# A change to a kernel

A Trainium2 kernel in raw Bass. Each change is traced through the code before it is run; then its result is given, and at the end why.

## The inputs

From the reference program:

~~~python
D_MODEL = 1024
BATCH = 1
SEQ = 256
DEPTH = 1
FOURIER_GROUPS = 4
FOURIER_GROUP_DIM = 128
D_FOURIER = FOURIER_GROUPS * FOURIER_GROUP_DIM
D_CONV = D_MODEL
CONV_WIDTH = 3
N_BRANCHES = 2
D_IN_PROJ = D_FOURIER + 3 * D_CONV + N_BRANCHES * D_MODEL
N_EXPERTS = 16
EC_CAPACITY = 2
D_EXPERT = 2048
N_MOD = 6
RMS_EPS = 1e-6
HEAD_DIM = 64
NSA_HEADS = 8
NSA_KV_GROUPS = 2
NSA_HPG = NSA_HEADS // NSA_KV_GROUPS
NSA_WIDTH = NSA_HEADS * HEAD_DIM
NSA_KV_WIDTH = NSA_KV_GROUPS * HEAD_DIM
CMP_LEN = 32
CMP_STRIDE = 16
CMP_HIDDEN = 2 * HEAD_DIM
SLC_BLOCK = 64
SLC_TOPN = 16
WINDOW = 512
MOBA_HEADS = 8
MOBA_WIDTH = MOBA_HEADS * HEAD_DIM
MOBA_BLOCK = 256
MOBA_TOPK = 3
TOTAL_HEADS = NSA_HEADS + MOBA_HEADS
Q_CHUNK = 32
COL_WIDTHS = (NSA_WIDTH, 6 * NSA_KV_WIDTH, 3 * NSA_HEADS, NSA_WIDTH, 3 * MOBA_WIDTH, MOBA_WIDTH, 2 * D_MODEL)
IN_COLS = NSA_WIDTH + 6 * NSA_KV_WIDTH + 3 * NSA_HEADS + NSA_WIDTH + 3 * MOBA_WIDTH + MOBA_WIDTH + 2 * D_MODEL
DEPTH_3 = 2
def setup_inputs(seed=0):
    out = dict(first_inputs(seed))
    for name, value in second_inputs(seed + 1).items():
        if name != "x":
            out[name + "_2"] = value
    for name, value in third_inputs(seed + 2).items():
        if name != "x":
            out[name + "_3"] = value
    return out
def setup_inputs(seed=0):
    import zlib
    import numpy as np
    out = dict(_drawn_inputs(seed))
    spreads = {}
    factors = {'g_norm_mix': 3.807,
     'b_gate': 8.0,
     'g_norm_moe': 5.534,
     'b_router': 8.0,
     'cmp_pe_k_2': 8.0,
     'na_rpb_3': 6.211,
     'diff_lambda_3': 6.296,
     'diff_subln_3': 2.78,
     'mla_q_norm_3': 8.0,
     'mla_kv_norm_3': 8.0}
    for name, (base, spread) in spreads.items():
        noise = np.random.default_rng([zlib.crc32(name.encode()), seed]).standard_normal(out[name].shape)
        drawn = base * np.exp(spread * noise) if base else spread * noise
        out[name] = __import__('jax').numpy.asarray(drawn.astype(out[name].dtype))
    for name, factor in factors.items():
        out[name] = (out[name] * factor).astype(out[name].dtype)
    return out
~~~

## The kernel

This version passes the check below. Parts that the changes do not touch are left out, as marked.

~~~python
import math
from contextlib import ExitStack
import numpy as np
import concourse.bass as bass
from concourse import mybir
ALU = mybir.AluOpType
ACT = mybir.ActivationFunctionType
AX_X = mybir.AxisListType.X
F32 = mybir.dt.float32
F32R = mybir.dt.float32r
P = 128
T = 256
TT = T // P
D = 1024
# ... lines 15 to 22 left out
BIG = 1e30
NHEAD = 16
HD = 64
NCMP = (T - 32) // 16 + 1
DFF = ((8 * D + 3 * 256 - 1) // (3 * 256)) * 256
FT = DFF // P
LAYERS = 2
# ... lines 30 to 32 left out
GRID_W, NA_ROWS, NA_COLS = 64, 8, 16
NA_SPAN = T // GRID_W
REL = 2 * T
NAREL = 2 * GRID_W
# ... lines 37 to 43 left out
def build_constants():
# ... lines 45 to 58 left out
    c["nawin"] = np.tile(np.where(out, BIG, 0.0), (2, NA_SPAN))
# ... lines 60 to 67 left out
    mult = sum(((np.abs(rel) <= w // 2) & (rel % d == 0)).astype(np.int64) for w, d in NDIL)
    add = np.zeros((P, REL))
# ... lines 70 to 72 left out
    at, pos = {}, 0
    for n in names:
        at[n] = (pos, c[n].shape[1])
# ... lines 76 to 83 left out
    return kept, at, dft, np.concatenate([tri, slots], axis=1).astype(np.float32), \
        np.concatenate([hot, add], axis=1).astype(np.float32)
def slope(i):
    return float(np.float32(2.0 ** (-8.0 * (i + 1) / NHEAD)))
def names(prefix, n):
    return [f"{prefix}{i}" for i in range(n)]
PIECES = (names("ada", 12) + names("n1_", 4) + names("uf", 2) + names("dfta", 4) + names("dftb", 2)
# ... lines 91 to 98 stand in the diff
LP = (names("n4_", 4) + ["qa0", "ka0", "va0", "qb0", "kb0", "vb0", "qc0", "kc0", "vc0", "cq", "ckv", "kr", "cqT", "ckvT"]
      + names("uq", 2) + names("ukv", 2) + names("qm", 2) + names("km", 2) + names("mix", 4) + names("wo3_", 4)
      + names("n5_", 4) + names("gu", 22) + names("down", 4))
# ... lines 102 to 118 left out
NJ3 = len(JOBS3)
# ... lines 120 to 163 left out
CH3 += [(f"dn{i}", L3AT[f"dn{i // 2}"], 2, D, 0, D, 2 * D * (i % 2), f"dn{i}") for i in range(11)]
assert len(CH3) % 2 == 0
C1AT, C2AT, C3AT = ({c[0]: i for i, c in enumerate(ch)} for ch in (CH1, CH2, CH3))
# ... lines 167 to 173 stand in the diff
for _i, _n in enumerate(_tail):
    PLAN2.append(("piece", _n))
    PLAN2 += [("job", j) for j in range(len(JOBS2) * _i // len(_tail), len(JOBS2) * (_i + 1) // len(_tail))]
def program(nc, a, cst_at, out):
    with ExitStack() as ctx:
        def sb(name, cols, parts=P):
            return ctx.enter_context(nc.sbuf_tensor(name, [parts, cols], F32))[:, :]
        def sem(name):
            return ctx.enter_context(nc.semaphore(name))
        def dram(name, shape):
            return nc.dram_tensor(name, shape, F32, kind="Internal").ap()
        def twice(name, cols):
            with nc.sbuf_tensor(name, [P, cols], F32) as t:
                t = t[:, :]
            return t, ctx.enter_context(nc.sbuf_tensor(name + "_r", [P, cols], F32R))[:, :]
        ring, ring_r = twice("ring", RINGM * SLOT)
        x = sb("x", TT * D).rearrange("p (t d) -> p t d", t=TT)
        xR = ctx.enter_context(nc.sbuf_tensor("xR", [P, 2 * KT * T], F32R))[:, :].rearrange("p (c k t) -> p c k t", c=2, k=KT)
# ... lines 192 to 197 left out
        psum = ctx.enter_context(nc.psum_tensor("psum", [P, 8, 512], F32))[:, :, :]
        def K(name):
            o, n = cst_at[name]
            return cst[:, o:o + n]
        def R(at, kt, c=2):
            return arena_r[:, at:at + c * kt * T].rearrange("p (c k t) -> p c k t", c=c, k=kt)
        ident, ones = K("ident"), K("ones")
# ... lines 205 to 270 left out
        zA = p2(D).rearrange("p (t n) -> p t n", t=TT)
        p2.at = 3 * D
# ... lines 273 to 278 left out
        hk = p2(64).rearrange("p (c n) -> p c n", c=2)
        kcT = p2(32)
        vcn = p2(2 * HD).rearrange("p (g n) -> p g n", g=2)
        vs = p2(TT * P).rearrange("p (t n) -> p t n", t=TT)
        vw = p2(TT * P).rearrange("p (t n) -> p t n", t=TT)
# ... lines 284 to 291 left out
        mBT = p2(KT * T).rearrange("p (k t) -> p k t", k=KT)
        xn3 = mAT.rearrange("p k t -> p (k t)").rearrange("p (t d) -> p t d", t=TT)
# ... lines 294 to 301 stand in the diff
        p3.at = 3 * D
        qk = p3(12 * T).rearrange("p (k t) -> p k t", k=12)
        mixR = R(3 * D, KT)
# ... lines 305 to 315 left out
        mix = p3(TT * D).rearrange("p (t d) -> p t d", t=TT)
        rp_ = mt2[:, 0:512]
        rp = rp_.rearrange("p (c t h n) -> p c t h n", c=4, t=TT, h=4)
        hsq = rp_.rearrange("p (t h n) -> p t h n", t=TT, h=4)
        rk = mt2[:, 512:512 + 4 * TT * 16].rearrange("p (c t n) -> p c t n", c=4, t=TT)
        pbuf3 = p3(2 * T).rearrange("p (b n) -> p b n", b=2)
        act_end = 3 * D + 2 * FT * T
        assert p3.at <= act_end
# ... lines 324 to 332 stand in the diff
            _p[0] += n
            assert _p[0] <= 512
            return stat[:, _p[0] - n:_p[0]]
        neghalf = small(2)
        mod = small(48)
        Am, Bm, Af, Bf = small(8), small(8), small(8), small(8)
# ... lines 339 to 345 stand in the diff
        subg = small(LAYERS * HD).rearrange("p (l n) -> p l n", l=LAYERS)
        hstat = small(16)
# ... lines 348 to 354 stand in the diff
        na_rep = dram("na_rep", (LAYERS * 4 * 7, GRID_W * NAREL))
        w_ready = [sem(f"w_ready{i}") for i in range(RING)]
# ... lines 357 to 385 left out
        w3_dn = sem("w3_dn")
        n3_sq, n3_ms, n3_rstd, n3_xn = (sem(n) for n in ("n3_sq", "n3_ms", "n3_rstd", "n3_xn"))
# ... lines 388 to 394 stand in the diff
        y_out = sem("y_out")
        act_done = sem("act_done")
        k_s, k_min, k_exp, k_t, k_p, k_o, k_done = (sem(n) for n in ("k_s", "k_min", "k_exp", "k_t", "k_p", "k_o", "k_done"))
        in_post = sem("in_post")
        kb_done, gn_done, m_done, y_done, x4_done = (sem(n) for n in ("kb_done", "gn_done", "m_done", "y_done", "x4_done"))
        j_s, j_min, j_exp, j_t, j_p, j_o, j_done = (sem(n) for n in ("j_s", "j_min", "j_exp", "j_t", "j_p", "j_o", "j_done"))
# ... lines 401 to 405 left out
        def chunk(blk, c):
            _, n, kt, width, c0, cols, at, _ = (CH1, CH2, CH3)[blk][c]
            lo = (n % RING) * SLOT + at
            w, low = (t[:, lo:lo + kt * width].rearrange("p (k c) -> p k c", k=kt)[:, :, c0:c0 + cols]
                      for t in (ring, ring_r))
            h0 = RING * SLOT + (c % 2) * 2048
            high = ring_r[:, h0:h0 + kt * cols].rearrange("p (k c) -> p k c", k=kt)
# ... lines 413 to 426 left out
        def bank_free(eng, i, l=None):
            if i >= 4:
                if l is None:
                    eng.wait_ge(g_free[i % 4], i // 4)
                else:
                    eng.wait_ge(g3_free[i % 4], l * (LPN // 4) + i // 4)
        def taken(eng, *idx, l=None):
            for i in idx:
                if l is None:
                    eng.wait_ge(g_free[i % 4], i // 4 + 1)
                else:
                    eng.wait_ge(g3_free[i % 4], l * (LPN // 4) + (i // 4 + 1))
        def G(i):
            return psum[:, i % 4, :]
# ... lines 441 to 454 left out
            def ahead(self, c):
                n = len((CH1, CH2, CH3)[self.blk])
                while self.next <= min(c + 2, n - 1):
                    self.split(self.next)
                    self.next += 1
        class High(Splitter):
            def split(self, c):
# ... lines 462 to 471 left out
                w, high, _ = chunk(blk, c)
                for k in halves(blk, c):
                    nc.scalar.copy(high[:, k, :], w[:, k, :]).then_inc(c_high[blk], 1)
        class Low(Splitter):
            def split(self, c):
                blk, l = self.blk, self.l
                w, high, low = chunk(blk, c)
                base = 0 if l is None else l * (2 * len(CH3))
                for i, k in enumerate(halves(blk, c)):
                    self.eng.wait_ge(c_high[blk], base + (2 * c + i + 1))
                    nc.vector.tensor_tensor(low[:, k, :], w[:, k, :], high[:, k, :].bitcast(F32),
                                            ALU.subtract).then_inc(c_low[blk], 1)
        def job3(j, l):
            kind, h, c, t = JOBS3[j]
            qs = slice(t * P, t * P + P)
            if kind == "mla":
                return dict(q=qmT[0:96, h, qs], k=kmT[0:96, h, :], widths=[P] * TT, bias=None,
                            v=[vd[:, i, h * HD:h * HD + HD] for i in range(TT)],
                            out=mix[:, t, 768 + h * HD:832 + h * HD], coef=None, first=True)
            b = ("na", "diff", "dil").index(kind)
            lo, n = (HD * (h % 2), HD) if kind != "diff" else (HD * (h % 2) + 32 * c, 32)
            bias = nab[:, h, t, :] if kind == "na" else t5b[:, h + 4 * (kind == "dil"), t, :]
            return dict(q=qk[lo:lo + n, 4 * b + h // 2, qs], k=qk[lo:lo + n, 4 * b + 2 + h // 2, :], widths=[P] * TT,
                        bias=bias, v=[v3[:, b, i, h * HD:h * HD + HD] for i in range(TT)],
                        out=mix[:, t, 256 * b + h * HD:256 * b + h * HD + HD],
                        coef=lamneg[:, bass.ds(l, 1)] if c else None, first=c == 0)
        def job2(j):
            br, h, t = JOBS2[j]
            lo = HD * (h % 2)
            g = h // 4
            qs = slice(t * P, t * P + P)
            part_ = slice(lo, lo + HD)
            out_ = (oB if br == "moba" else oA)[:, t, h * HD:h * HD + HD]
            dist = K("dist")[:, 0:P] if t == 0 else K("dist")[:, P:P + T]
            nk = P * (t + 1)
            if br == "cmp":
                return dict(q=qaT[part_, h // 2, qs], k=kcT[part_, g * NCMP:(g + 1) * NCMP], widths=[NCMP],
                            dist=K("cmpdist")[:, 16 * t:16 * t + NCMP], slope=slope(2 * h),
                            v=[vcn[0:NCMP, g, :]], out=out_, coef=gn[:, t, h:h + 1], first=True)
            if br == "moba":
                return dict(q=qbT[part_, h // 2, qs], k=kbT[part_, h // 2, 0:nk], widths=[P] * (t + 1), dist=dist,
                            slope=slope(2 * h + 1), v=[vbn[:, i, h * HD:h * HD + HD] for i in range(t + 1)],
                            out=out_, coef=None, first=True)
            kk, vv, i = (ksT, vs, 1) if br == "slc" else (kwT, vw, 2)
            return dict(q=qaT[part_, h // 2, qs], k=kk[part_, g, 0:nk], widths=[P] * (t + 1), dist=dist,
                        slope=slope(2 * h), v=[vv[:, u, g * HD:g * HD + HD] for u in range(t + 1)],
                        out=out_, coef=gn[:, t, 8 * i + h:8 * i + h + 1], first=False)
# ... lines 519 to 673 left out
        def _(pool):
# ... lines 675 to 678 left out
            nc.gpsimd.memset(halfs, -0.5).then_inc(consts_set, 1)
            def rstd_of(k):
                pool.wait_ge(n_sq, 2 * k + 2)
                nc.gpsimd.tensor_scalar(rstd, ssq, 1.0 / D, EPS, ALU.mult, ALU.add).then_inc(n_ms, 1)
# ... lines 683 to 685 left out
                nc.gpsimd.tensor_tensor(rstd, rstd, neghalf, ALU.pow).then_inc(n_rstd, 1)
# ... lines 687 to 697 left out
            pool.dma_start(na_rep.rearrange("r (q n) -> r q n", q=GRID_W),
                           na_row.unsqueeze(1).broadcast_to([56, GRID_W, NAREL])).then_inc(rel_na, 16)
            pool.wait_ge(rel_st, 16)
            pool.dma_start(t5_rep[:, 0:P * REL].rearrange("r (q n) -> r q n", q=P),
                           t5_row.unsqueeze(1).broadcast_to([8, P, REL])).then_inc(rel_rep, 16)
# ... lines 703 to 707 left out
            nc.gpsimd.memset(acc.rearrange("p t d -> p (t d)"), 0.0).then_inc(e_acc, 1)
            rstd_of(2)
# ... lines 710 to 741 stand in the diff
                for t in range(TT):
                    nc.scalar.activation(xn[:, t, :], src[:, t, :], ACT.Square,
                                         accum_out=ssq[:, t:t + 1]).then_inc(sq, 1)
            act.wait_ge(v_cols, 1)
            act.wait_ge(consts_set, 2)
            nc.scalar.activation(csil[:, :, 0:1], vec1[:, 64:72].unsqueeze(2), ACT.Silu).then_inc(c_act, 1)
# ... lines 748 to 750 left out
            nc.scalar.activation(lamexp, lamsum, ACT.Exp).then_inc(lam_e, 1)
            for u in range(12):
# ... lines 753 to 756 left out
                nc.scalar.copy(part[:, u % 2, :], G(i)).then_inc(g_free[i % 4], 1)
            high = High(act, 0)
# ... lines 759 to 765 left out
            for g in range(4):
                i = AT[f"dfta{g}"]
                piece(act, i)
                nc.scalar.copy(Bcs[:, g, :], G(i)).then_inc(g_free[i % 4], 1)
# ... lines 770 to 778 left out
            for b, (nm, dstT) in enumerate((("ga", gaT), ("gb", gbT))):
                for h in range(4):
# ... lines 781 to 783 left out
                    for m in range(2):
                        k = 2 * h + m
                        o = nc.scalar.activation(dstT[:, k, :], G(i)[:, m * T:m * T + T], ACT.Sigmoid,
                                                 bias=vec1[:, 96 + 8 * b + k:97 + 8 * b + k])
# ... lines 788 to 795 left out
            for h in range(4):
                i = AT[f"h2n{h}"]
                piece(act, i)
                nc.scalar.copy(h2n[:, h // 2, 512 * (h % 2):512 * (h % 2) + 512], G(i)).then_inc(g_free[i % 4], 1)
# ... lines 800 to 803 left out
            with act.Fori(0, NE) as e:
                act.wait_ge(e_unit, e * UPE + 4)
                nc.scalar.activation(sil, psum[:, 0, :], ACT.Silu).then_inc(e_sil, 1)
                act.wait_ge(e_hTp, e + 1)
                nc.scalar.copy(hT.rearrange("p s n -> p (s n)"), psum[:, 3, :]).then_inc(e_hT, 1)
                act.wait_ge(e_unit, e * UPE + UPE)
                nc.scalar.copy(ysb, psum[:, 2, 0:T]).then_inc(e_y, 1)
# ... lines 811 to 814 left out
            high = High(act, 1)
            high.ahead(-1)
            def take(name, d, func=ACT.Copy, scale=1.0, src=None, l=None):
                i = AT[name] if l is None else LAT[name]
                piece(act, i, l)
                src = G(i) if src is None else src(G(i))
                free = g_free if l is None else g3_free
                return nc.scalar.activation(d, src, func, scale=scale).then_inc(free[i % 4], 1)
            def two(g):
# ... lines 824 to 829 left out
            high.ahead(C2AT["ksvs"])
            take("vs", vs, src=lambda g: two(g[:, 0:2 * P]))
            high.ahead(C2AT["kwvw"])
# ... lines 833 to 849 stand in the diff
                act.wait_ge(turned, base + (j + 1))
                if j >= 2:
# ... lines 852 to 869 stand in the diff
                elif n[:2] == "kb":
                    take(n, kbT[:, 2 * h:2 * h + 2, :], src=two)
                elif n[:2] == "vb":
# ... lines 873 to 879 stand in the diff
                        high.ahead(C2AT[f"{nm}{h}"])
            for h in range(4):
                high.ahead(C2AT[f"wo2_{h}"])
# ... lines 883 to 885 left out
            Q = {"qa0": (0, -SC), "ka0": (2, 1.0), "qb0": (4, -((HD // 2) ** -0.5)), "kb0": (6, 1.0), "qc0": (8, -SC),
                 "kc0": (10, 1.0)}
            with act.Fori(0, LAYERS) as l:
                act.wait_ge(x4_done, l + 1)
                squares(mix, sq=n3_sq)
                high = High(act, 2, l)
# ... lines 892 to 900 stand in the diff
                        high.ahead(C3AT[c])
                    if n in Q:
                        at, sc = Q[n]
# ... lines 904 to 910 left out
                    elif n == "kr":
                        take(n, krn, src=lambda g: two(g[:, 0:64]), l=l)
                        nc.scalar.drain()
                        for t in range(TT):
                            nc.scalar.activation(cqT[:, t, :], cqn[:, t, :], ACT.Square,
                                                 accum_out=hstat[:, t:t + 1]).then_inc(h_sq, 1)
                            nc.scalar.activation(ckvT[:, 0, t * P:t * P + P], ckvn[:, t, :], ACT.Square,
                                                 accum_out=hstat[:, 2 + t:3 + t]).then_inc(h_sq, 1)
# ... lines 919 to 922 left out
                    elif n[:3] == "ukv":
# ... lines 924 to 928 left out
                        nc.scalar.copy(vd[:, t, :].rearrange("p (h n) -> p h n", h=4),
                                       g[:, :, 1, :]).then_inc(g3_free[i % 4], 1)
# ... lines 931 to 937 stand in the diff
                squares(mix, sq=n3_sq)
                for i in range(11):
# ... lines 940 to 946 left out
            act.wait_ge(x4_done, LAYERS + 1)
            squares(mix, sq=n3_sq)
        @block.tensor
        def _(pe):
            def mm(o, l, r, s=True, e=True):
                return nc.tensor.matmul(o, l, r, start=s, stop=e)
# ... lines 953 to 981 left out
            def rows3(i, blk, name, xs, l=None, c0=0, width=256):
                wh, wl = split_ready(blk, name, l)
                kt = wh.shape[1]
                bank_free(pe, i, l)
                for t in range(TT):
                    ts = slice(t * P, t * P + P)
                    o = product(G(i)[:, t * width:(t + 1) * width],
                                [((xs[0][:, k, ts], xs[1][:, k, ts]),
                                  (wh[:, k, c0:c0 + width], wl[:, k, c0:c0 + width]), k == 0, k == kt - 1)
                                 for k in range(kt)])
                return ready(o, l)
# ... lines 993 to 1165 left out
            cols3(AT["kc"], 1, "kc", xs)
            cols3(AT["ks"], 1, "ksvs", xs, ms=1)
            rows3(AT["vs"], 1, "ksvs", xs, c0=P, width=P)
# ... lines 1169 to 1174 stand in the diff
            pe.wait_ge(kb_done, 1)
            for c in range(2):
                w = W(U2AT["w1"], 16, P, 2048 * c)
# ... lines 1178 to 1183 stand in the diff
            w = slot(U2AT["kvwg"])[:, KT * 280:KT * 280 + 3 * HD]
            mm(G(i)[:, 0:2 * NCMP], w[:, 0:P], hk[:, 0, 0:2 * NCMP]).then_inc(g_ready, 1)
            i = AT["vcn"]
# ... lines 1187 to 1189 left out
            o.then_inc(g_ready, 1)
            def scores(j, J, s_, m_, base=0):
# ... lines 1192 to 1213 stand in the diff
            for kind, n in PLAN2:
                if kind == "job":
# ... lines 1216 to 1230 stand in the diff
                bank_free(pe, i)
                src = (oA, oB)[h // 2]
# ... lines 1233 to 1246 left out
            with pe.Fori(0, LAYERS) as l:
                def unit3(n):
                    pe.wait_ge(w3_ready[n % RING], landed3(n, l))
                def W3(n, kt, c, at=0):
                    return slot(n)[:, at:at + kt * c].rearrange("p (k c) -> p k c", k=kt)
# ... lines 1252 to 1258 stand in the diff
                    if kind == "job":
                        br = JOBS3[n][0]
                        if br not in done:
                            done.add(br)
                            need = {"na": ("qa0", "ka0", "va0"), "diff": ("qb0", "kb0", "vb0"),
# ... lines 1264 to 1273 stand in the diff
                        (rows3 if n[0] == "v" or n == "cq" else cols3)(i, 2, n, xs, l)
                    elif n == "ckv":
# ... lines 1276 to 1299 left out
                    else:
                        pe.wait_ge(rope_q if n[0] == "q" else rope_k, l + 1)
                        bank_free(pe, i, l)
                        for m in range(2):
                            for t in range(TT):
# ... lines 1305 to 1313 stand in the diff
                for h in range(4):
                    rows3(LAT[f"wo3_{h}"], 2, f"wo3_{h}", (mixR[:, 0], mixR[:, 1]), l)
# ... lines 1316 to 1336 left out
        def _(dve):
            v = nc.vector
            xs = (xR[:, 0], xR[:, 1])
# ... lines 1340 to 1535 left out
            v.tensor_tensor(x, x, acc, ALU.add).then_inc(x2_done, 1)
# ... lines 1537 to 1541 left out
            low = Low(dve, 1)
# ... lines 1543 to 1570 left out
            doubled("ks", ksT)
            low.ahead(C2AT["ksvs"])
# ... lines 1573 to 1622 stand in the diff
            v.tensor_tensor(oA, oA, zA, ALU.mult)
            v.tensor_tensor(oB, oB, zB, ALU.mult).then_inc(y_done, 1)
# ... lines 1625 to 1628 left out
            for q in range(2):
                for nm, gate in (("wa", mAT), ("wb", mBT)):
                    for h in (2 * q, 2 * q + 1):
# ... lines 1632 to 1637 left out
                        if nm == "wb":
# ... lines 1639 to 1642 left out
                            parts(temp(h), xs, slice(2 * h, 2 * h + 2)).then_inc(m_done, 1)
# ... lines 1644 to 1646 left out
            dve.wait_ge(n_rstd, 5)
            for t in range(TT):
# ... lines 1649 to 1654 stand in the diff
                v.drain()
                v.tensor_copy(Am, vec2[:, bass.ds(l * KT + 8, KT)])
# ... lines 1657 to 1660 left out
                def normed3(need):
                    dve.wait_ge(n3_rstd, need)
                    for t in range(TT):
                        o = v.tensor_scalar(mix[:, t, :], x[:, t, :], rstd[:, t:t + 1], None, ALU.mult)
                    o.then_inc(n3_xn, 1)
# ... lines 1666 to 1684 stand in the diff
                        low.ahead(C3AT[c])
                    if n == "kr":
                        dve.wait_ge(h_rstd, l + 1)
# ... lines 1688 to 1701 left out
                    elif n == "uq1":
# ... lines 1703 to 1710 left out
                        v.tensor_tensor(x2, rp[:, 2, :, :, :], rp[:, 3, :, :, :], ALU.add).then_inc(rope_q, 1)
                    elif n == "ukv1":
# ... lines 1713 to 1715 left out
                            v.tensor_tensor(rk[:, c, :, :], u, f, ALU.mult)
                        v.drain()
# ... lines 1718 to 1737 stand in the diff
                    parts(pair(G(i)), (mixR[:, 0], mixR[:, 1]), slice(2 * h, 2 * h + 2)).then_inc(g3_free[i % 4], 1)
                for h in range(4):
# ... lines 1740 to 1743 left out
                    v.tensor_tensor(x[:, :, c], G(i).rearrange("p (t n) -> p t n", t=TT), x[:, :, c],
                                    ALU.add).then_inc(g3_free[i % 4], 1)
                    v.drain().then_inc(xm_done, 1)
                normed3(l * 2 + 2)
                modulated(LAT["n5_0"], Af, None, l)
                for i in range(11):
# ... lines 1750 to 1754 left out
                    v.tensor_tensor(temp(i), pair(G(n)), pair(silu[i % 2]), ALU.mult).then_inc(g3_free[n % 4], 1)
# ... lines 1756 to 1759 left out
                for q in range(4):
                    i = LAT[f"down{q}"]
                    piece(dve, i, l)
                    xs = x[:, q // 2, 512 * (q % 2):512 * (q % 2) + 512]
                    v.tensor_tensor(xs, G(i), xs, ALU.add).then_inc(g3_free[i % 4], 1)
                v.drain().then_inc(x4_done, 1)
            dve.wait_ge(in_fin, 16)
            dve.wait_ge(n3_rstd, LAYERS * 2 + 1)
            for t in range(TT):
                v.scalar_tensor_tensor(x[:, t, :], x[:, t, :], rstd[:, t:t + 1], gbc, ALU.mult, ALU.mult).then_inc(y_out, 1)
# ... lines 1770 to 1782 left out
    arrays.update(c_kept=kept, c_dft=dft, c_moe=moe, c_rel=rel)
# ... lines 1784 to 1789 left out
~~~

## The check

Each version is built for the chip and then run in the instruction-level simulator with its race detector on. The run must end, and the outputs must be finite and agree with the reference within bounds. A version can fail by a data race, a semaphore race, a deadlock, NaN or inf, wrong values, a read of memory that it has not written, or a refusal by the build. The simulator fills memory that was never written with NaN and refuses most reads of bytes that still belong to an earlier tile. The race detector takes semaphore waits and drains, with what follows from them, as order. Queue order serves between TensorE's matmuls and transposes, except in the row-tile case below; on another engine it does not order a compute instruction's write after an earlier compute instruction's read, whatever the distance. It also counts as data races, when nothing orders them, two engines on one PSUM bank and 32-partition quadrant, reads included; two matmuls from different row tiles of one tiling mode into one bank and quadrant; and two Pool instructions in which different Q7 cores both read or both write the same 16 partitions, the cores being counted from each operand's start partition. A wait on an engine's compute instruction covers its earlier compute instructions. Most reads of SBUF or PSUM bytes last written under another tensor's name are refused, padding included.

## Change 1, to the kernel above

~~~diff
--- before.py
+++ after.py
@@ -91,8 +91,8 @@
           + names("v", 4) + names("b", 4) + names("c", 4) + names("ga", 4) + names("gb", 4)
           + names("wf", 4) + names("wc", 4) + names("wo", 4) + names("n2_", 4) + names("h2n", 4)
           + ["rt", "pt", "mk", "pos"]
-          + names("n3_", 4) + names("qa", 2) + ["kc", "ks", "vs", "kw", "vw", "gnsa", "hk", "kcT", "vcn"]
-          + names("za", 2) + names("qb", 2) + names("kb", 2) + names("vb", 2) + names("zb", 2)
+          + names("n3_", 4) + names("qa", 2) + ["kc", "ks", "vs", "kw", "vw", "gnsa", "za0", "hk", "za1", "kcT", "vcn"]
+          + names("qb", 2) + names("kb", 2) + names("vb", 2) + names("zb", 2)
           + names("mA", 4) + names("mB", 4) + names("yt", 4)
           + ["wa0", "wa1", "wb0", "wb1", "wa2", "wa3", "wb2", "wb3"] + names("wo2_", 4))
 AT = {n: i for i, n in enumerate(PIECES)}
@@ -167,7 +167,7 @@
 NSA_JOBS = [(br, h, t) for h in range(8) for t in range(TT) for br in ("cmp", "slc", "win")]
 MOBA_JOBS = [("moba", h, t) for h in range(8) for t in range(TT)]
 JOBS2 = NSA_JOBS + MOBA_JOBS
-_tail = (names("za", 2) + names("qb", 2) + names("kb", 2) + names("vb", 2) + names("zb", 2) + names("mA", 4)
+_tail = (names("qb", 2) + names("kb", 2) + names("vb", 2) + names("zb", 2) + names("mA", 4)
          + names("mB", 4))
 PLAN2 = []
 NJ2 = len(JOBS2)
@@ -294,8 +294,7 @@
         mixn = mBT.rearrange("p k t -> p (k t)").rearrange("p (t d) -> p t d", t=TT)
         yjunk = arena[:, 3 * D:5 * D].rearrange("p (t d) -> p t d", t=TT)
         pj = Place(p2.at)
-        sbuf = pj(2 * T).rearrange("p (b n) -> p b n", b=2)
-        ebuf = pj(2 * T).rearrange("p (b n) -> p b n", b=2)
+        sbuf = pj(4 * T).rearrange("p (b n) -> p b n", b=4)
         pbuf = pj(2 * T).rearrange("p (b n) -> p b n", b=2)
         p3 = Place(0)
         nab = p3(8 * T).rearrange("p (h t n) -> p h t n", h=4, t=TT)
@@ -324,9 +323,8 @@
         p3.at = act_end
         t5b = p3(8 * TT * T).rearrange("p (h t n) -> p h t n", h=8, t=TT)
         pj.at = p3.at
-        sbuf3 = pj(2 * T).rearrange("p (b n) -> p b n", b=2)
-        ebuf3 = pj(2 * T).rearrange("p (b n) -> p b n", b=2)
-        silu = [b.rearrange("p b n -> p (b n)") for b in (sbuf3, ebuf3)]
+        sbuf3 = pj(4 * T).rearrange("p (b n) -> p b n", b=4)
+        silu = [sbuf3[:, 2 * b:2 * b + 2, :].rearrange("p b n -> p (b n)") for b in range(2)]
         st = Place(0)
         st.at = 0
         def small(n, _p=[0]):
@@ -339,7 +337,7 @@
         ssq, rstd = small(2), small(2)
         rmax, rsum, rrec = small(2), small(2), small(2)
         negmax = small(2)
-        jmin, jsum, jrec = small(2), small(2), small(2)
+        jmin, jsum, jrec = small(4), small(4), small(4)
         lamneg = small(LAYERS)
         lamsum = small(4)
         lamexp = small(4)
@@ -348,7 +346,7 @@
         hrstd = small(8)
         halfs = small(8)
         subl = small(HD)
-        spare = small(NJ3 + 5)
+        spare = small(NJ3)
         t5_row = dram("t5_row", (8, REL))
         t5_rep = dram("t5_rep", (8, (P + 1) * REL))
         na_row = dram("na_row", (LAYERS * 4 * 7, NAREL))
@@ -388,7 +386,7 @@
         h_sq, h_rstd, h_ms = sem("h_sq"), sem("h_rstd"), sem("h_ms")
         d_sq, d_rstd, d_ms = sem("d_sq"), sem("d_rstd"), sem("d_ms")
         lat_n, rope_q, rope_k, mix_done = (sem(n) for n in ("lat_n", "rope_q", "rope_k", "mix_done"))
-        xm_done, nab_done = sem("xm_done"), sem("nab_done")
+        xm_done = sem("xm_done")
         in_t5, in_na, in_fin, in_lam = sem("in_t5"), sem("in_na"), sem("in_fin"), sem("in_lam")
         in_rel, rel_st, rel_rep, rel_na = sem("in_rel"), sem("rel_st"), sem("rel_rep"), sem("rel_na")
         lam_s, lam_e = sem("lam_s"), sem("lam_e")
@@ -710,32 +708,36 @@
             pool.wait_ge(x3_done, 1)
             pool.dma_start(gbc, a["norm_post_2"].partition_broadcast(P).squeeze(1)).then_inc(in_post, 16)
             rstd_of(3)
+            def bias_loads(l):
+                for h in range(4):
+                    for t in range(TT):
+                        for r in range(2):
+                            row = l * 28 + (h * 7 + 3 - 2 * t - r)
+                            src = na_rep[row:row + 4, GRID_W - 1:GRID_W - 1 + GRID_W * (NAREL - 1)]
+                            src = src.rearrange("r (q w) -> q r w", w=NAREL - 1)[:, :, 0:GRID_W]
+                            pool.dma_start(nab[GRID_W * r:GRID_W * r + GRID_W, h, t, :].rearrange("p (r n) -> p r n", r=4),
+                                           src).then_inc(in_na, 16)
+            pool.wait_ge(y_done, 1)
+            bias_loads(0)
             rstd_of(4)
-            def roots(at_, dst_, src, widths, sq, ms, need, at):
+            def roots(dst_, src, widths, sq, ms, need, at):
                 pool.wait_ge(sq, need)
-                nc.gpsimd.tensor_tensor(spare[:, NJ3 + at_:NJ3 + at_ + 1], halfs[:, 0:1], halfs[:, 0:1], ALU.mult)
                 for lo, hi, w in widths:
                     o = nc.gpsimd.tensor_scalar(dst_[:, lo:hi], src[:, lo:hi], 1.0 / w, EPS, ALU.mult, ALU.add)
                     o.then_inc(ms, 1)
                 pool.wait_ge(ms, at)
                 n = widths[-1][1]
                 return nc.gpsimd.tensor_tensor(dst_[:, 0:n], dst_[:, 0:n], halfs[:, 0:n], ALU.pow)
-            with pool.Fori(0, LAYERS) as l:
-                pool.wait_ge(x4_done, l + 1)
-                for h in range(4):
-                    for t in range(TT):
-                        for r in range(2):
-                            qr = 2 * t + r
-                            src = na_rep[bass.ds(l * 28 + (h * 7 + 3 - qr), 4), GRID_W - 1:GRID_W - 1 + GRID_W * (NAREL - 1)]
-                            src = src.rearrange("r (q w) -> q r w", w=NAREL - 1)[:, :, 0:GRID_W]
-                            pool.dma_start(nab[GRID_W * r:GRID_W * r + GRID_W, h, t, :].rearrange("p (r n) -> p r n", r=4),
-                                           src).then_inc(in_na, 16)
-                roots(0, rstd, ssq, [(0, 2, D)], n3_sq, n3_ms, l * 4 + 2, l * 2 + 1).then_inc(n3_rstd, 1)
-                roots(1, hrstd, hstat, [(0, 2, 256), (2, 4, P)], h_sq, h_ms, l * 4 + 4, l * 2 + 2).then_inc(h_rstd, 1)
-                roots(2, hrstd, hstat, [(0, 8, HD)], d_sq, d_ms, l + 1, l + 1).then_inc(d_rstd, 1)
-                roots(3, rstd, ssq, [(0, 2, D)], n3_sq, n3_ms, l * 4 + 4, l * 2 + 2).then_inc(n3_rstd, 1)
+            for l in range(LAYERS):
+                roots(rstd, ssq, [(0, 2, D)], n3_sq, n3_ms, l * 4 + 2, l * 2 + 1).then_inc(n3_rstd, 1)
+                roots(hrstd, hstat, [(0, 2, 256), (2, 4, P)], h_sq, h_ms, l * 4 + 4, l * 2 + 2).then_inc(h_rstd, 1)
+                if l + 1 < LAYERS:
+                    pool.wait_ge(k_done, l * NJ3 + 8)
+                    bias_loads(l + 1)
+                roots(hrstd, hstat, [(0, 8, HD)], d_sq, d_ms, l + 1, l + 1).then_inc(d_rstd, 1)
+                roots(rstd, ssq, [(0, 2, D)], n3_sq, n3_ms, l * 4 + 4, l * 2 + 2).then_inc(n3_rstd, 1)
             pool.dma_start(gbc, a["final_norm_3"].unsqueeze(0).partition_broadcast(P).squeeze(1)).then_inc(in_fin, 16)
-            roots(4, rstd, ssq, [(0, 2, D)], n3_sq, n3_ms, LAYERS * 4 + 2, LAYERS * 2 + 1).then_inc(n3_rstd, 1)
+            roots(rstd, ssq, [(0, 2, D)], n3_sq, n3_ms, LAYERS * 4 + 2, LAYERS * 2 + 1).then_inc(n3_rstd, 1)
         @block.scalar
         def _(act):
             def squares(xn, src=x, sq=n_sq):
@@ -833,17 +835,18 @@
             take("vw", vw, src=lambda g: two(g[:, 0:2 * P]))
             high.ahead(C2AT["gnsa"])
             take("gnsa", gn, ACT.Sigmoid, src=lambda g: two(g[:, 0:48]))
+            high.ahead(C2AT["za0"])
+            take("za0", zA[:, :, 0:256], ACT.Silu, src=two)
             take("hk", hk[:, :, 0:2 * NCMP], ACT.Silu, src=lambda g: two(g[:, 0:64])[:, :, 0:2 * NCMP])
+            high.ahead(C2AT["za1"])
+            take("za1", zA[:, :, 256:512], ACT.Silu, src=two)
             take("kcT", kcT[:, 0:2 * NCMP], src=lambda g: g[:, 0:2 * NCMP])
             take("vcn", vcn[0:NCMP, :, :], src=lambda g: two(g[0:NCMP, 0:2 * HD]))
-            def exp_of(j, J, mins, exps, turned, ended, base=0, sbuf=sbuf, ebuf=ebuf):
-                b = j % 2
+            def exp_of(j, J, mins, exps, base=0, sbuf=sbuf):
+                b = j % 4
                 act.wait_ge(mins, base + (j + 1))
                 nk = sum(J["widths"])
-                if j >= 2:
-                    act.wait_ge(turned, base + (j - 1))
-                    act.wait_ge(ended, base + (j - 1))
-                nc.scalar.activation(ebuf[:, b, 0:nk], sbuf[:, b, 0:nk], ACT.Exp, bias=jmin[:, b:b + 1], scale=-1.0,
+                nc.scalar.activation(sbuf[:, b, 0:nk], sbuf[:, b, 0:nk], ACT.Exp, bias=jmin[:, b:b + 1], scale=-1.0,
                                      accum_out=jsum[:, b:b + 1]).then_inc(exps, 1)
             def probs_of(j, J, turned, used, probs, base=0, pbuf=pbuf):
                 b = j % 2
@@ -852,18 +855,16 @@
                     act.wait_ge(used, base + (j - 1))
                 w = J["widths"]
                 d = pbuf[0:w[0], b, 0:len(w) * P]
-                nc.scalar.copy(d, psum[0:w[0], 6, 0:len(w) * P]).then_inc(probs, 1)
+                nc.scalar.copy(d, psum[0:w[0], 6, b * T:b * T + len(w) * P]).then_inc(probs, 1)
             for kind, n in PLAN2:
                 if kind == "job":
-                    exp_of(n, job2(n), j_min, j_exp, j_t, j_done)
-                    if n >= 1:
-                        probs_of(n - 1, job2(n - 1), j_t, j_o, j_p)
+                    if n >= 2:
+                        probs_of(n - 2, job2(n - 2), j_t, j_o, j_p)
+                    exp_of(n, job2(n), j_min, j_exp)
                     continue
                 h = int(n[-1])
                 high.ahead(C2AT[n])
-                if n[:2] == "za":
-                    take(n, zA[:, :, 256 * h:256 * h + 256], ACT.Silu, src=two)
-                elif n[:2] == "zb":
+                if n[:2] == "zb":
                     take(n, zB[:, :, 256 * h:256 * h + 256], ACT.Silu, src=two)
                 elif n[:2] == "qb":
                     take(n, qbT[:, 2 * h:2 * h + 2, :], scale=-SC, src=two)
@@ -873,7 +874,8 @@
                     take(n, vbn[:, :, 256 * h:256 * h + 256], src=two)
                 else:
                     take(n, (mAT if n[1] == "A" else mBT)[:, 2 * h:2 * h + 2, :], ACT.Sigmoid, src=two)
-            probs_of(len(JOBS2) - 1, job2(len(JOBS2) - 1), j_t, j_o, j_p)
+            for j in (NJ2 - 2, NJ2 - 1):
+                probs_of(j, job2(j), j_t, j_o, j_p)
             for q in range(2):
                 for nm in ("wa", "wb"):
                     for h in (2 * q, 2 * q + 1):
@@ -892,9 +894,9 @@
                 high.ahead(-1)
                 for kind, n in PLAN3:
                     if kind == "job":
-                        exp_of(n, job3(n, l), k_min, k_exp, k_t, k_done, l * NJ3, sbuf3, ebuf3)
-                        if n >= 1:
-                            probs_of(n - 1, job3(n - 1, l), k_t, k_o, k_p, l * NJ3, pbuf3)
+                        if n >= 2:
+                            probs_of(n - 2, job3(n - 2, l), k_t, k_o, k_p, l * NJ3, pbuf3)
+                        exp_of(n, job3(n, l), k_min, k_exp, l * NJ3, sbuf3)
                         continue
                     c = "ckvkr" if n == "kr" else n
                     if c in C3AT:
@@ -931,7 +933,8 @@
                     elif n[:2] in ("qm", "km"):
                         h = 2 * int(n[-1])
                         take(n, (qmT if n[0] == "q" else kmT)[0:96, h:h + 2, :], src=lambda g: two(g[0:96, :]), l=l)
-                probs_of(NJ3 - 1, job3(NJ3 - 1, l), k_t, k_o, k_p, l * NJ3, pbuf3)
+                for j in (NJ3 - 2, NJ3 - 1):
+                    probs_of(j, job3(j, l), k_t, k_o, k_p, l * NJ3, pbuf3)
                 for h in range(4):
                     high.ahead(C3AT[f"wo3_{h}"])
                 act.wait_ge(xm_done, l * 4 + 4)
@@ -1169,6 +1172,7 @@
             cols3(AT["kw"], 1, "kwvw", xs, ms=1)
             rows3(AT["vw"], 1, "kwvw", xs, c0=P, width=P)
             rows3(AT["gnsa"], 1, "gnsa", xs, width=24)
+            rows3(AT["za0"], 1, "za0", xs)
             unit2(U2AT["w1"])
             i = AT["hk"]
             bank_free(pe, i)
@@ -1178,6 +1182,7 @@
                 for l in range(16):
                     o = mm(G(i)[:, 32 * c:32 * c + 2 * NCMP], w[:, l, :], kb2[:, c, l, 0:2 * NCMP], l == 0, l == 15)
             o.then_inc(g_ready, 1)
+            rows3(AT["za1"], 1, "za1", xs)
             taken(pe, AT["hk"])
             i = AT["kcT"]
             bank_free(pe, i)
@@ -1192,22 +1197,23 @@
                 if j >= 2:
                     pe.wait_ge(m_, base + (j - 1))
                 mm(psum[:, 4 + j % 2, 0:sum(J["widths"])], J["q"], J["k"]).then_inc(s_, 1)
-            def turn(j, J, x_, p_, t_, base=0, ebuf=ebuf):
+            def turn(j, J, x_, p_, t_, base=0, sbuf=sbuf):
                 pe.wait_ge(x_, base + (j + 1))
-                if j >= 1:
-                    pe.wait_ge(p_, base + j)
+                if j >= 2:
+                    pe.wait_ge(p_, base + (j - 1))
                 at = 0
                 for i, w in enumerate(J["widths"]):
-                    o = nc.tensor.transpose(psum[0:w, 6, i * P:i * P + P], ebuf[:, j % 2, at:at + w], ident)
+                    c = T * (j % 2) + i * P
+                    o = nc.tensor.transpose(psum[0:w, 6, c:c + P], sbuf[:, j % 4, at:at + w], ident)
                     at += w
                 o.then_inc(t_, 1)
             def values(j, J, p_, d_, o_, base=0, pbuf=pbuf):
                 pe.wait_ge(p_, base + (j + 1))
-                if j >= 1:
-                    pe.wait_ge(d_, base + j)
-                n = len(J["widths"])
+                if j >= 2:
+                    pe.wait_ge(d_, base + (j - 1))
+                n, c = len(J["widths"]), HD * (j % 2)
                 for i, w in enumerate(J["widths"]):
-                    o = mm(psum[:, 7, 0:HD], pbuf[0:w, j % 2, i * P:i * P + P], J["v"][i], i == 0, i == n - 1)
+                    o = mm(psum[:, 7, c:c + HD], pbuf[0:w, j % 2, i * P:i * P + P], J["v"][i], i == 0, i == n - 1)
                 o.then_inc(o_, 1)
             NJ = len(JOBS2)
             taken(pe, *[AT[n] for n in ("qa0", "qa1", "ks", "kw", "vs", "vw", "kcT", "vcn")])
@@ -1216,15 +1222,16 @@
                     if n == len(NSA_JOBS):
                         taken(pe, *[AT[m] for m in ("qb0", "qb1", "kb0", "kb1", "vb0", "vb1")])
                     scores(n, job2(n), j_s, j_min)
-                    if n >= 1:
-                        turn(n - 1, job2(n - 1), j_exp, j_p, j_t)
                     if n >= 2:
-                        values(n - 2, job2(n - 2), j_p, j_done, j_o)
+                        turn(n - 2, job2(n - 2), j_exp, j_p, j_t)
+                    if n >= 3:
+                        values(n - 3, job2(n - 3), j_p, j_done, j_o)
                     continue
                 (cols3 if n[0] in "mqk" else rows3)(AT[n], 1, n, xs)
-            turn(NJ - 1, job2(NJ - 1), j_exp, j_p, j_t)
             for j in (NJ - 2, NJ - 1):
-                values(j, job2(j), j_p, j_done, j_o)
+                turn(j, job2(j), j_exp, j_p, j_t)
+                values(j - 1, job2(j - 1), j_p, j_done, j_o)
+            values(NJ - 1, job2(NJ - 1), j_p, j_done, j_o)
             pe.wait_ge(y_done, 1)
             for h in range(4):
                 i = AT[f"yt{h}"]
@@ -1252,7 +1259,6 @@
                 pe.wait_ge(n3_xn, l * 2 + 1)
                 turn_x(LAT["n4_0"], mix, l)
                 taken(pe, *range(4), l=l)
-                pe.wait_ge(nab_done, l + 1)
                 win = ["qa0", "ka0", "va0", "qb0", "kb0", "vb0", "qc0", "kc0", "vc0", "cq"]
                 done = set()
                 for kind, n in PLAN3:
@@ -1264,10 +1270,10 @@
                                     "dil": ("qc0", "kc0", "vc0"), "mla": ("qm0", "qm1", "km0", "km1", "ukv0", "ukv1")}[br]
                             taken(pe, *[LAT[m] for m in need], l=l)
                         scores(n, job3(n, l), k_s, k_min, l * NJ3)
-                        if n >= 1:
-                            turn(n - 1, job3(n - 1, l), k_exp, k_p, k_t, l * NJ3, ebuf3)
                         if n >= 2:
-                            values(n - 2, job3(n - 2, l), k_p, k_done, k_o, l * NJ3, pbuf3)
+                            turn(n - 2, job3(n - 2, l), k_exp, k_p, k_t, l * NJ3, sbuf3)
+                        if n >= 3:
+                            values(n - 3, job3(n - 3, l), k_p, k_done, k_o, l * NJ3, pbuf3)
                         continue
                     i = LAT[n]
                     if n in win:
@@ -1305,9 +1311,10 @@
                                 src = (qdn if n[0] == "q" else kcat)[:, t, 2 * int(n[-1]) + m, :]
                                 o = nc.tensor.transpose(G(i)[0:96, m * T + t * P:m * T + t * P + P], src, ident)
                         ready(o, l)
-                turn(NJ3 - 1, job3(NJ3 - 1, l), k_exp, k_p, k_t, l * NJ3, ebuf3)
                 for j in (NJ3 - 2, NJ3 - 1):
-                    values(j, job3(j, l), k_p, k_done, k_o, l * NJ3, pbuf3)
+                    turn(j, job3(j, l), k_exp, k_p, k_t, l * NJ3, sbuf3)
+                    values(j - 1, job3(j - 1, l), k_p, k_done, k_o, l * NJ3, pbuf3)
+                values(NJ3 - 1, job3(NJ3 - 1, l), k_p, k_done, k_o, l * NJ3, pbuf3)
                 pe.wait_ge(mix_done, l + 1)
                 turn_x(LAT["mix0"], mix, l)
                 taken(pe, *[LAT[f"mix{h}"] for h in range(4)], l=l)
@@ -1573,50 +1580,53 @@
             doubled("kw", kwT)
             low.ahead(C2AT["kwvw"])
             low.ahead(C2AT["gnsa"])
+            low.ahead(C2AT["za0"])
+            low.ahead(C2AT["za1"])
             taken(dve, AT["gnsa"])
             for t in range(TT):
                 o = v.tensor_scalar(gn[:, t, 0:8], gn[:, t, 0:8], K("cmpvalid")[:, t:t + 1], None, ALU.mult)
             v.drain()
-            def least(j, J, s_, x_, m_, base=0, sbuf=sbuf):
-                b = j % 2
+            def least(j, J, s_, t_, m_, base=0, sbuf=sbuf):
+                b = j % 4
                 nk = sum(J["widths"])
+                scored = psum[:, 4 + j % 2, 0:nk]
                 dve.wait_ge(s_, base + (j + 1))
-                if j >= 2:
-                    dve.wait_ge(x_, base + (j - 1))
+                if j >= 4:
+                    dve.wait_ge(t_, base + (j - 3))
                 if "dist" in J:
-                    v.scalar_tensor_tensor(sbuf[:, b, 0:nk], J["dist"], J["slope"], psum[:, 4 + b, 0:nk],
-                                           ALU.mult, ALU.add)
+                    v.scalar_tensor_tensor(sbuf[:, b, 0:nk], J["dist"], J["slope"], scored, ALU.mult, ALU.add)
                     v.drain()
                     v.tensor_reduce(jmin[:, b:b + 1], sbuf[:, b, 0:nk], AX_X, ALU.min).then_inc(m_, 1)
                 elif J["bias"] is None:
-                    v.tensor_copy(sbuf[:, b, 0:nk], psum[:, 4 + b, 0:nk])
-                    v.tensor_reduce(jmin[:, b:b + 1], psum[:, 4 + b, 0:nk], AX_X, ALU.min).then_inc(m_, 1)
+                    v.tensor_copy(sbuf[:, b, 0:nk], scored)
+                    v.tensor_reduce(jmin[:, b:b + 1], scored, AX_X, ALU.min).then_inc(m_, 1)
                 else:
                     v.memset(spare[:, j:j + 1], 0.0)
-                    v.tensor_tensor_reduce(sbuf[:, b, 0:nk], psum[:, 4 + b, 0:nk], J["bias"], 1.0, 3e38,
+                    v.tensor_tensor_reduce(sbuf[:, b, 0:nk], scored, J["bias"], 1.0, 3e38,
                                            ALU.add, ALU.min, jmin[:, b:b + 1]).then_inc(m_, 1)
             def finish(j, J, x_, o_, d_, base=0):
-                b = j % 2
+                b = j % 4
                 dve.wait_ge(x_, base + (j + 1))
                 v.reciprocal(jrec[:, b:b + 1], jsum[:, b:b + 1])
                 v.drain()
                 if J["coef"] is not None:
                     v.tensor_tensor(jrec[:, b:b + 1], jrec[:, b:b + 1], J["coef"], ALU.mult)
                     v.drain()
+                c = HD * (j % 2)
                 dve.wait_ge(o_, base + (j + 1))
                 if J["first"]:
-                    v.tensor_scalar(J["out"], psum[:, 7, 0:HD], jrec[:, b:b + 1], None, ALU.mult).then_inc(d_, 1)
+                    v.tensor_scalar(J["out"], psum[:, 7, c:c + HD], jrec[:, b:b + 1], None, ALU.mult).then_inc(d_, 1)
                 else:
-                    v.scalar_tensor_tensor(J["out"], psum[:, 7, 0:HD], jrec[:, b:b + 1], J["out"],
+                    v.scalar_tensor_tensor(J["out"], psum[:, 7, c:c + HD], jrec[:, b:b + 1], J["out"],
                                            ALU.mult, ALU.add).then_inc(d_, 1)
             for kind, n in PLAN2:
                 if kind == "job":
-                    least(n, job2(n), j_s, j_exp, j_min)
-                    if n >= 2:
-                        finish(n - 2, job2(n - 2), j_exp, j_o, j_done)
+                    least(n, job2(n), j_s, j_t, j_min)
+                    if n >= 3:
+                        finish(n - 3, job2(n - 3), j_exp, j_o, j_done)
                 else:
                     low.ahead(C2AT[n])
-            for j in (NJ2 - 2, NJ2 - 1):
+            for j in range(NJ2 - 3, NJ2):
                 finish(j, job2(j), j_exp, j_o, j_done)
             v.drain()
             taken(dve, *[AT[m] for m in ("za0", "za1", "zb0", "zb1")])
@@ -1649,6 +1659,25 @@
                 v.scalar_tensor_tensor(mixn[:, t, :], mixn[:, t, :], rstd[:, t:t + 1], gbc, ALU.mult, ALU.mult)
             v.drain()
             v.tensor_tensor(x, x, mixn, ALU.add).then_inc(x4_done, 1)
+            def biases(l):
+                dve.wait_ge(in_na, l * (16 * 16) + 16 * 16)
+                for h in range(4):
+                    for t in range(TT):
+                        v.scalar_tensor_tensor(nab[:, h, t, :], nab[:, h, t, :], -1.0, K("nawin"), ALU.mult, ALU.add)
+                v.drain()
+            mb = mix[:, :, 256:512].rearrange("p t (h n) -> p t h n", h=4)
+            def head_squares():
+                v.drain()
+                v.tensor_tensor(hsq, mb, mb, ALU.mult)
+                v.drain()
+                v.tensor_reduce(hstat[:, 0:8], hsq.rearrange("p t h n -> p (t h) n"), AX_X, ALU.add).then_inc(d_sq, 1)
+            def head_norms(l):
+                dve.wait_ge(d_rstd, l + 1)
+                hr = hrstd.rearrange("p (t h) -> p t h", t=TT).unsqueeze(3).broadcast_to([P, TT, 4, HD])
+                v.tensor_tensor(mb, mb, hr, ALU.mult)
+                v.drain()
+                for t in range(TT):
+                    v.tensor_tensor(mb[:, t, :, :], mb[:, t, :, :], subl.unsqueeze(1).broadcast_to([P, 4, HD]), ALU.mult)
             cos = K("cos").rearrange("p (t n) -> p t n", t=TT)
             sin = K("sin").rearrange("p (t n) -> p t n", t=TT)
             with dve.Fori(0, LAYERS) as l:
@@ -1666,19 +1695,20 @@
                 normed3(l * 2 + 1)
                 low = Low(dve, 2, l)
                 low.ahead(-1)
-                dve.wait_ge(in_na, l * (16 * 16) + 16 * 16)
-                for h in range(4):
-                    for t in range(TT):
-                        o = v.scalar_tensor_tensor(nab[:, h, t, :], nab[:, h, t, :], -1.0, K("nawin"), ALU.mult, ALU.add)
-                o.then_inc(nab_done, 1)
                 modulated(LAT["n4_0"], Am, None, l)
                 for kind, n in PLAN3:
                     if kind == "job":
                         if n == 8:
                             dve.wait_ge(in_t5, 16 * 16)
-                        least(n, job3(n, l), k_s, k_exp, k_min, l * NJ3, sbuf3)
-                        if n >= 2:
-                            finish(n - 2, job3(n - 2, l), k_exp, k_o, k_done, l * NJ3)
+                        if n == 0:
+                            biases(l)
+                        least(n, job3(n, l), k_s, k_t, k_min, l * NJ3, sbuf3)
+                        if n >= 3:
+                            finish(n - 3, job3(n - 3, l), k_exp, k_o, k_done, l * NJ3)
+                        if n == 33:
+                            head_squares()
+                        elif n == 36:
+                            head_norms(l)
                         continue
                     c = "ckvkr" if n == "kr" else n
                     if c in C3AT:
@@ -1718,20 +1748,9 @@
                         wide = [rk[:, c, :, :].unsqueeze(2).broadcast_to([P, TT, 4, 16]) for c in range(4)]
                         v.tensor_tensor(kcat[:, :, :, 64:80], wide[0], wide[1], ALU.subtract)
                         v.tensor_tensor(kcat[:, :, :, 80:96], wide[2], wide[3], ALU.add).then_inc(rope_k, 1)
-                for j in (NJ3 - 2, NJ3 - 1):
+                for j in range(NJ3 - 3, NJ3):
                     finish(j, job3(j, l), k_exp, k_o, k_done, l * NJ3)
-                v.drain()
-                mb = mix[:, :, 256:512].rearrange("p t (h n) -> p t h n", h=4)
-                v.tensor_tensor(hsq, mb, mb, ALU.mult)
-                v.drain()
-                v.tensor_reduce(hstat[:, 0:8], hsq.rearrange("p t h n -> p (t h) n"), AX_X, ALU.add).then_inc(d_sq, 1)
-                dve.wait_ge(d_rstd, l + 1)
-                hr = hrstd.rearrange("p (t h) -> p t h", t=TT).unsqueeze(3).broadcast_to([P, TT, 4, HD])
-                v.tensor_tensor(mb, mb, hr, ALU.mult)
-                v.drain()
-                for t in range(TT):
-                    o = v.tensor_tensor(mb[:, t, :, :], mb[:, t, :, :], subl.unsqueeze(1).broadcast_to([P, 4, HD]), ALU.mult)
-                o.then_inc(mix_done, 1)
+                v.drain().then_inc(mix_done, 1)
                 for h in range(4):
                     i = LAT[f"mix{h}"]
                     piece(dve, i, l)
~~~

### Trace

1. Hunks in order.
- PIECES, _tail: za0 and za1 move before hk and kcT; the AT indices, and with them banks G(i) and g_free counts, shift.
- sbuf, sbuf3: four slots, ebuf removed; silu is carved from sbuf3.
- jmin, jsum, jrec grow to 4; spare shrinks by 5; nab_done goes.
- Pool: nab loads for layer 0 follow y_done, for layer 1 follow k_done ≥ 8; Fori becomes a Python loop; the spare writes in roots go.
- Act: za takes; Exp in place; exp_of loses two waits; probs_of reads bank 6 at b*T and lags two jobs.
- PE: za rows3; nab_done wait removed; turn writes bank 6 at T*(j%2); values writes bank 7 at HD*(j%2); the p_ and d_ waits are loosened by one job; lags 2 and 3.
- DVE: low.ahead for za; least waits on t_; finish reads bank 7 at c with lag 3; biases at job 0; head_squares at 33; head_norms at 36; mix_done on a drain.

2. Sizes and indices. sbuf takes 4*T where sbuf and ebuf took 2*T each, so the arena is unchanged. stat grows by 6 − 5 = 1 word; the total against 512 cannot be formed from the printed lines. Bank 6 columns end at 256 + 256 = 512 and bank 7 columns at 128, both inside one bank. in_na: 16 DMAs × 16 = 256 a layer, matching `l * (16 * 16) + 16 * 16`. Row range: l=0, h=0, t=1, r=1 gives row 0; l=1, h=3, t=0, r=0 gives 28+21+3 = 52, rows 52..55 of 56.

3. The za pieces. The new PIECES order is gnsa, za0, hk, za1, kcT, vcn. PE issues rows3(za0), hk, rows3(za1), kcT, and Act takes in the same order, so g_ready and g_free counts stay in step. The order of CH2 and the ring slots behind za are left out; no verdict rests on them.

4. Can the job pipeline deadlock? Per step n: PE runs scores(n), turn(n−2), values(n−3); Act runs probs(n−2), exp(n); DVE runs least(n), finish(n−3). turn(0) needs exp(0), from Act step 0, which needs least(0), which needs scores(0). probs(0) at Act step 2 needs turn(0) at PE step 2. values(0) at PE step 3 needs probs(0). finish(0) at DVE step 3 needs values(0). least(4) needs j_t ≥ 1, from PE step 2. The tail runs turn(62), values(61), turn(63), values(62), values(63), and values(63) needs j_done ≥ 62, finish(61), which needs only values(61). Each wait points to an earlier or same-step producer with no cycle.

5. Slot reuse in SBUF. least(4) overwrites sbuf slot 0 and jmin[0]; `dve.wait_ge(t_, base + (j - 3))` covers turn(0), which waited on exp(0). exp(4) overwrites jsum[0], read by the reciprocal in finish(0) at DVE step 3; a `v.drain()` follows it, least(4) comes later, and exp(4) waits j_min ≥ 5. The removed `ended` wait is thus replaced. pbuf slot reuse keeps `act.wait_ge(used, base + (j - 1))`.

6. Bank 6. turn(j) writes `psum[0:w, 6, c:c + P]` and now waits only `p_ ≥ base + (j - 1)` for j ≥ 2, which is probs(j−2). probs(j−1) reads `psum[0:w[0], 6, b * T:...]` on Act. Is turn(1) ordered against probs(0)?
- JOBS2[0] = ("cmp", 0, 0), widths [15]: turn(0) writes partitions 0..14, columns 0..127; probs(0) reads the same.
- JOBS2[1] = ("slc", 0, 0), widths [128]: turn(1) writes partitions 0..127, columns 256..383. Quadrant 0 is shared.
- PE step 3 issues scores(3), waiting j_min ≥ 2, then turn(1), waiting j_exp ≥ 2 only, since j = 1 skips the p_ wait.
- Act order is exp(0), exp(1), probs(0), exp(2). j_exp ≥ 2 is raised by exp(1), before probs(0).
- A piece between the jobs: _tail has 2+2+2+2+4+4 = 16 names over 64 jobs, so PLAN2 is qb0, jobs 0..3, qb1, jobs 4..7. No piece wait lies between steps 2 and 3.
- The wait j_p ≥ 1 arrives in values(0), issued after turn(1).
- In the other direction, probs(0) waits j_t ≥ 1, turn(0) alone.
Neither access follows from the other. The Trainium skill, PSUM — Partial Sum Buffer, states that two engines on one bank and quadrant collide even at disjoint columns, and that guarding must go by bank and quadrant. The check counts this pair as a data race. The old `pe.wait_ge(p_, base + j)` was the line that ordered it.

7. Middle and last trips on bank 6. turn(30) at PE step 32: preceding waits are j_p ≥ 29 (its own, and values(28) at step 31), meaning probs(28), and j_exp ≥ 31; exp(30) follows probs(28) on Act, while probs(29) is issued at step 31. A piece falls before job 32, and its bank_free refers to a take four pieces back, too early to cover probs(29). turn(63) follows values(61), j_p ≥ 62, and its j_exp ≥ 64 does not cover probs(62), issued after exp(63). The pair is unordered throughout.

8. Bank 7. values(1) at PE step 4 writes columns 64..127 on all 128 partitions with no d_ wait (j < 2). finish(0) reads columns 0..63 at DVE step 3. The piece qb1 and scores(4) (j_min ≥ 3, least(2)) precede it, turn(2) needs exp(2), and probs(1) precedes exp(3); least(3) itself is issued before finish(0). Nothing ties values(1) to finish(0): a second bank conflict, one step after the first. Accumulation groups in bank 7 run one after another on PE, so `start` clears no open group.

9. Remaining places. `bias_loads(0)` after y_done writes nab at arena offset 0..2047; which block-2 tiles share those bytes is left out. k_done ≥ 8 covers finish(7), issued after least(0..10), and the `n == 8` wait for in_t5 points to eight "na" jobs, so layer 1's loads follow the reads. nab is read only by DVE, in biases and, behind the drain in biases, in least, so the loss of nab_done on PE opens nothing there. Whether the diff jobs finish by n = 33 depends on JOBS3, left out. In roots the pow of one call reads dst_ before the next call's tensor_scalar writes it; the sq waits reach that through the DVE's rstd waits for the printed cases.

10. Weighing. No printed line points to a build refusal or a deadlock. The bank 6 pair turn(1) and probs(0) is unordered by construction on every schedule, and the bank 7 pair values(1) and finish(0) follows it. The unseen overlap under nab comes after y_done, later than both. The forecast is a data race, a PSUM bank conflict on bank 6 in the first jobs of block 2.

Verdict before the run: it fails with a data race (chance of passing: 4 in 100).

### Result

The version failed with a data race.

~~~text
PsumBankConflict: PSUM bank conflict (core 0): Activation READ(psum) and the earlier PE WRITE(psum) both use PSUM bank 6, partitions 0-31, and nothing orders them: the earlier instruction is PE instruction #4824 and engine Activation is only synchronized with PE instructions through #4822.
Prior Instruction I-4834 :  PE Matmult wait:S[j_exp]>=2 out=[dt.float32@psum_set+3328:[[4096, 128], [1, 128]]] in=[dt.float32@cst_set:[[994, 128], [1, 128]], dt.float32@arena_set+18448:[[19728, 128], [1, 128]]] start_tensor_calc=True stop_tensor_calc=True is_transpose=True tile_size=(128, 128) tile_position=(0, 0)  update:S[j_t]++1
Current Instruction I-930 : ACT TensorCopy wait:S[j_t]>=1 out=[dt.float32@arena_set+19216:[[19728, 15], [1, 128]]] in=[dt.float32@psum_set+3072:[[4096, 15], [1, 128]]]  update:S[j_p]++1
~~~

## Trying a fix

Step 6 found it: column 3328 is turn(1), column 3072 over 15 partitions is probs(0), both bank 6; #4822 to #4824 is that gap. Step 8 names bank 7's twin. Each PE write must wait for the previous job's reader, so `p_` and `d_` need count `base + j`.

~~~diff
--- before.py
+++ after.py
@@ -1200,6 +1200,6 @@
             def turn(j, J, x_, p_, t_, base=0, sbuf=sbuf):
                 pe.wait_ge(x_, base + (j + 1))
-                if j >= 2:
-                    pe.wait_ge(p_, base + (j - 1))
+                if j >= 1:
+                    pe.wait_ge(p_, base + j)
                 at = 0
                 for i, w in enumerate(J["widths"]):
@@ -1210,6 +1210,6 @@
             def values(j, J, p_, d_, o_, base=0, pbuf=pbuf):
                 pe.wait_ge(p_, base + (j + 1))
-                if j >= 2:
-                    pe.wait_ge(d_, base + (j - 1))
+                if j >= 1:
+                    pe.wait_ge(d_, base + j)
                 n, c = len(J["widths"]), HD * (j % 2)
                 for i, w in enumerate(J["widths"]):
~~~

turn(j) now follows probs(j-1), and values(j) follows finish(j-1), closing both banks in blocks 2 and 3. No cycle arises: probs(n-3) and finish(n-4) belong to step n-1, before turn(n-2) and values(n-3). In the tail finish(61) needs only values(61). Space is unchanged. The remaining risk is a fault hidden later: `bias_loads(0)` may overlap tiles still read after y_done, and head_squares rests on the left-out JOBS3. A pass is likelier. Chance of passing: 80 in 100.

The patched version passed the check.

The pass confirms that the two restored waits suffice in the simulator; the patched version was not run on a chip. The patch cures the fault. It gives up the overlap of a PE write with the previous job's reader in banks 6 and 7, so the column halves there no longer buy any. The bank 7 wait was not tested alone.

## Why change 1 failed

The Trainium skill, PSUM — Partial Sum Buffer, gives the rule that decides the case: two engines may not use one bank and quadrant unordered, even at disjoint columns. Before the change, `pe.wait_ge(p_, base + j)` for `j >= 1` protected bank 6. A chip would be harmed when the two overlap: the page reports status 1004 and wrong data for colliding reads (not run on a chip).

The trace in hindsight. Step 6 decided it, and it holds. Steps 3 and 9 left CH2, JOBS3 and the bytes under `nab` open, and step 9 inferred eight "na" jobs from `n == 8`. Steps 7 and 8 did not consider the left-out `split_ready` waits of the pieces; step 6 does not need them, since no piece lies between its steps 2 and 3. The patched version leaves the `za` move, `bias_loads` and the calls at 33 and 36 untouched and passes, which closes those doubts in the simulator only. The failing run stopped before it reported on the bank 7 pair of step 8.

To carry over. When a change double-buffers inside one PSUM bank by column offset and loosens the PE's wait by one job, check that any two accesses by different engines to that bank and quadrant, reads included, are still ordered one way or the other. Here that means each PE write after the other engine's read of the previous job. Disjoint columns give no protection.
